# Start-up reordered: input, constant and norm-gain loads spread over two DMA issuers, gain transpose moved later on the tensor engine

A Trainium2 kernel in Tile, reviewed for correctness before it was run.

## The reference

~~~python
import math
import jax
import jax.numpy as jnp
from jax import lax
import numpy as np
D_MODEL = 1024
BATCH = 1
SEQ = 512
DEPTH = 1
N_HEADS_A = 8
HEAD_DIM = 64
WIDTH_A = N_HEADS_A * HEAD_DIM
KV_RANK = 128
IDX_HEADS = 8
IDX_DIM = 64
TOPK_MAX = 256
N_HEADS_B = 8
WIDTH_B = N_HEADS_B * HEAD_DIM
BLOCK_Q = 128
N_BUCKETS = 32
MAX_EXACT = N_BUCKETS // 2
MAX_DISTANCE = 128
ATTN_SCALE = HEAD_DIM ** -0.5
IDX_SCALE = (IDX_HEADS ** -0.5) * (IDX_DIM ** -0.5)
N_GROUPS = 4
EXPERTS_PER_GROUP = 8
N_EXPERTS = N_GROUPS * EXPERTS_PER_GROUP
D_EXPERT = 256
TOP_K_INNER = 2
PLE_DIM = 256
EPS = 1e-6
_COLS = [
    ("q_a", WIDTH_A),
    ("c_kv", KV_RANK),
    ("q_idx", IDX_HEADS * IDX_DIM),
    ("k_idx", IDX_DIM),
    ("w_idx", IDX_HEADS),
    ("qkv_b", 3 * WIDTH_B),
    ("gate_a", D_MODEL),
    ("gate_b", D_MODEL),
]
IN_COLS = sum(c for _, c in _COLS)
kernel_name = "hybrid_dsa_stickbreak_hmoe_block"
def _rmsnorm(x, g):
    xf = x.astype(jnp.float32)
    y = xf * lax.rsqrt(jnp.mean(xf * xf, axis=-1, keepdims=True) + EPS)
    return (y * g.astype(jnp.float32)).astype(x.dtype)
def _split_cols(proj):
    out = []
    start = 0
    for _, width in _COLS:
        out.append(proj[..., start:start + width])
        start += width
    return out
def _t5_bucket(dist):
    dist = jnp.maximum(dist, 0)
    d_f = jnp.maximum(dist, 1).astype(jnp.float32)
    large = MAX_EXACT + (jnp.log(d_f / MAX_EXACT) / math.log(MAX_DISTANCE / MAX_EXACT)
                         * (N_BUCKETS - MAX_EXACT)).astype(jnp.int32)
    large = jnp.minimum(large, N_BUCKETS - 1)
    return jnp.where(dist < MAX_EXACT, dist, large)
def _dsa_branch(q, c_kv, q_idx, k_idx, w_idx, w_uk, w_uv, rel_bias):
    b, s = q.shape[0], q.shape[1]
    n_sel = min(TOPK_MAX, s // 4)
    n_blocks = s // BLOCK_Q
    q_abs = jnp.einsum("bshd,hcd->bshc", q, w_uk)
    key_pos = jnp.arange(s, dtype=jnp.int32)
    gather = jax.vmap(lambda c, i: c[i])
    def block(i):
        start = i * BLOCK_Q
        t = start + jnp.arange(BLOCK_Q, dtype=jnp.int32)
        qa = lax.dynamic_slice_in_dim(q_abs, start, BLOCK_Q, axis=1)
        qi = lax.dynamic_slice_in_dim(q_idx, start, BLOCK_Q, axis=1)
        wi = lax.dynamic_slice_in_dim(w_idx, start, BLOCK_Q, axis=1).astype(jnp.float32)
        rel = jax.nn.relu(jnp.einsum("bqhe,bse->bqhs", qi, k_idx).astype(jnp.float32))
        score = jnp.einsum("bqhs,bqh->bqs", rel, wi)
        causal = key_pos[None, :] <= t[:, None]
        score = jnp.where(causal[None], score, -jnp.inf)
        _, idx = lax.top_k(score, n_sel)
        valid = idx <= t[None, :, None]
        c_sel = gather(c_kv, idx)
        logits = jnp.einsum("bqhc,bqkc->bhqk", qa, c_sel).astype(jnp.float32) * ATTN_SCALE
        bias = rel_bias[_t5_bucket(t[None, :, None] - idx)]
        logits = logits + jnp.transpose(bias, (0, 3, 1, 2)).astype(jnp.float32)
        logits = jnp.where(valid[:, None], logits, -jnp.inf)
        probs = jax.nn.softmax(logits, axis=-1).astype(c_sel.dtype)
        return jnp.einsum("bhqk,bqkc->bqhc", probs, c_sel)
    o = lax.map(block, jnp.arange(n_blocks, dtype=jnp.int32))
    o = jnp.moveaxis(o, 0, 1).reshape(b, s, N_HEADS_A, KV_RANK)
    return jnp.einsum("bshc,hcd->bshd", o, w_uv)
def _stick_breaking_branch(q, k, v):
    b, s = q.shape[0], q.shape[1]
    n_blocks = s // BLOCK_Q
    key_pos = jnp.arange(s, dtype=jnp.int32)
    def block(i):
        start = i * BLOCK_Q
        t = start + jnp.arange(BLOCK_Q, dtype=jnp.int32)
        qb = lax.dynamic_slice_in_dim(q, start, BLOCK_Q, axis=1)
        z = jnp.einsum("bqhd,bshd->bhqs", qb, k).astype(jnp.float32) * ATTN_SCALE
        mask = (key_pos[None, :] < t[:, None])[None, None]
        log_1m = jnp.where(mask, jax.nn.log_sigmoid(-z), 0.0)
        after = lax.cumsum(log_1m, axis=3, reverse=True) - log_1m
        log_a = jax.nn.log_sigmoid(z) + after
        a = jnp.where(mask, jnp.exp(log_a), 0.0).astype(v.dtype)
        return jnp.einsum("bhqs,bshd->bqhd", a, v)
    o = lax.map(block, jnp.arange(n_blocks, dtype=jnp.int32))
    return jnp.moveaxis(o, 0, 1).reshape(b, s, N_HEADS_B, HEAD_DIM)
def _hier_moe(h, w_r1, b_r1, w_r2, b_r2, w_gate, w_up, w_down):
    b, s, d = h.shape
    hf = h.reshape(b * s, d)
    n_tok = b * s
    g_logits = jnp.matmul(hf, w_r1).astype(jnp.float32) + b_r1.astype(jnp.float32)
    g_prob = jax.nn.softmax(g_logits, axis=-1)
    g_sel = jnp.argmax(g_logits, axis=-1)
    p_g = jnp.take_along_axis(g_prob, g_sel[:, None], axis=1)[:, 0]
    e_logits = jnp.einsum("nd,gde->nge", hf, w_r2).astype(jnp.float32) + b_r2.astype(jnp.float32)
    e_sel = jnp.take_along_axis(e_logits, g_sel[:, None, None], axis=1)[:, 0]
    top_v, top_i = lax.top_k(e_sel, TOP_K_INNER)
    w_inner = jax.nn.softmax(top_v, axis=-1)
    inner = jnp.sum(jax.nn.one_hot(top_i, EXPERTS_PER_GROUP, dtype=jnp.float32) * w_inner[..., None], axis=1)
    comb = (jax.nn.one_hot(g_sel, N_GROUPS, dtype=jnp.float32)[:, :, None]
            * inner[:, None, :] * p_g[:, None, None])
    comb = comb.reshape(n_tok, N_EXPERTS).astype(h.dtype)
    out = jnp.zeros_like(hf)
    for e in range(N_EXPERTS):
        hid = jax.nn.silu(jnp.matmul(hf, w_gate[e])) * jnp.matmul(hf, w_up[e])
        out = out + comb[:, e:e + 1] * jnp.matmul(hid, w_down[e])
    return out.reshape(b, s, d)
def setup_inputs(seed: int = 0) -> dict:
    key = jax.random.key(seed)
    ks = jax.random.split(key, 24)
    f32 = jnp.float32
    def nrm(k, shape, fan_in):
        return jax.random.normal(k, shape, f32) * (fan_in ** -0.5)
    def gain(k, shape):
        return 1.0 + 0.05 * jax.random.normal(k, shape, f32)
    return {
        "x": jax.random.normal(ks[0], (BATCH, SEQ, D_MODEL), f32),
        "p": jax.random.normal(ks[1], (DEPTH, BATCH, SEQ, PLE_DIM), f32),
        "attn_norm": gain(ks[2], (DEPTH, D_MODEL)),
        "w_in": nrm(ks[3], (DEPTH, D_MODEL, IN_COLS), D_MODEL),
        "kv_norm": gain(ks[4], (DEPTH, KV_RANK)),
        "w_uk": nrm(ks[5], (DEPTH, N_HEADS_A, KV_RANK, HEAD_DIM), KV_RANK),
        "w_uv": nrm(ks[6], (DEPTH, N_HEADS_A, KV_RANK, HEAD_DIM), KV_RANK),
        "rel_bias": 0.5 * jax.random.normal(ks[7], (N_BUCKETS, N_HEADS_A), f32),
        "w_branch_a": nrm(ks[8], (DEPTH, WIDTH_A, D_MODEL), WIDTH_A),
        "w_branch_b": nrm(ks[9], (DEPTH, WIDTH_B, D_MODEL), WIDTH_B),
        "w_out": nrm(ks[10], (DEPTH, D_MODEL, D_MODEL), D_MODEL),
        "ffn_norm": gain(ks[11], (DEPTH, D_MODEL)),
        "w_r1": nrm(ks[12], (DEPTH, D_MODEL, N_GROUPS), D_MODEL),
        "b_r1": 0.01 * jax.random.normal(ks[13], (DEPTH, N_GROUPS), f32),
        "w_r2": nrm(ks[14], (DEPTH, N_GROUPS, D_MODEL, EXPERTS_PER_GROUP), D_MODEL),
        "b_r2": 0.01 * jax.random.normal(ks[15], (DEPTH, N_GROUPS, EXPERTS_PER_GROUP), f32),
        "w_gate": nrm(ks[16], (DEPTH, N_EXPERTS, D_MODEL, D_EXPERT), D_MODEL),
        "w_up": nrm(ks[17], (DEPTH, N_EXPERTS, D_MODEL, D_EXPERT), D_MODEL),
        "w_down": nrm(ks[18], (DEPTH, N_EXPERTS, D_EXPERT, D_MODEL), D_EXPERT),
        "ple_norm": gain(ks[19], (DEPTH, D_MODEL)),
        "w_ple_gate": nrm(ks[20], (DEPTH, D_MODEL, D_MODEL), D_MODEL),
        "w_ple": nrm(ks[21], (DEPTH, PLE_DIM, D_MODEL), PLE_DIM),
        "final_norm": gain(ks[22], (D_MODEL,)),
    }
def reference(x, p, attn_norm, w_in, kv_norm, w_uk, w_uv, rel_bias, w_branch_a, w_branch_b,
              w_out, ffn_norm, w_r1, b_r1, w_r2, b_r2, w_gate, w_up, w_down,
              ple_norm, w_ple_gate, w_ple, final_norm):
    b, s, _ = x.shape
    for i in range(DEPTH):
        h = _rmsnorm(x, attn_norm[i])
        proj = jnp.matmul(h, w_in[i])
        q_a, c_kv, q_idx, k_idx, w_idx, qkv_b, gate_a, gate_b = _split_cols(proj)
        q_a = q_a.reshape(b, s, N_HEADS_A, HEAD_DIM)
        c_kv = _rmsnorm(c_kv, kv_norm[i])
        q_idx = q_idx.reshape(b, s, IDX_HEADS, IDX_DIM)
        w_idx = w_idx * IDX_SCALE
        q_b, k_b, v_b = jnp.split(qkv_b.reshape(b, s, 3, N_HEADS_B, HEAD_DIM), 3, axis=2)
        o_a = _dsa_branch(q_a, c_kv, q_idx, k_idx, w_idx, w_uk[i], w_uv[i], rel_bias)
        o_b = _stick_breaking_branch(q_b[:, :, 0], k_b[:, :, 0], v_b[:, :, 0])
        y_a = jnp.matmul(o_a.reshape(b, s, WIDTH_A), w_branch_a[i])
        y_b = jnp.matmul(o_b.reshape(b, s, WIDTH_B), w_branch_b[i])
        merged = jax.nn.sigmoid(gate_a) * y_a + jax.nn.sigmoid(gate_b) * y_b
        x = x + jnp.matmul(merged, w_out[i])
        h2 = _rmsnorm(x, ffn_norm[i])
        x = x + _hier_moe(h2, w_r1[i], b_r1[i], w_r2[i], b_r2[i], w_gate[i], w_up[i], w_down[i])
        h3 = _rmsnorm(x, ple_norm[i])
        x = x + jnp.matmul(p[i], w_ple[i]) * jax.nn.sigmoid(jnp.matmul(h3, w_ple_gate[i]))
    return _rmsnorm(x, final_norm)
_drawn_inputs = setup_inputs
def setup_inputs(seed=0):
    import zlib
    import numpy as np
    out = dict(_drawn_inputs(seed))
    spreads = {}
    factors = {'kv_norm': 3.131, 'b_r1': 8.0, 'b_r2': 6.96, 'ple_norm': 18.36}
    for name, (base, spread) in spreads.items():
        noise = np.random.default_rng([zlib.crc32(name.encode()), seed]).standard_normal(out[name].shape)
        drawn = base * np.exp(spread * noise) if base else spread * noise
        out[name] = jnp.asarray(drawn.astype(out[name].dtype))
    for name, factor in factors.items():
        out[name] = (out[name] * factor).astype(out[name].dtype)
    return out
~~~

## The kernel before

This version passed the check below.

Parts that the change does not touch are left out, as marked.

~~~python
import math
from contextlib import ExitStack
import numpy as np
import concourse.bass as bass
import concourse.tile as tile
from concourse import mybir
from concourse._compat import with_exitstack
F32 = mybir.dt.float32
F32R = mybir.dt.float32r
I32 = mybir.dt.int32
AF = mybir.ActivationFunctionType
ALU = mybir.AluOpType
AX = mybir.AxisListType
PSUM = bass.MemoryType.PSUM
DRAM = bass.MemoryType.DRAM
P = 128
S = 512
D = 1024
NT = S // P
KD = D // P
H = 8
HD = 64
EPS = 1e-6
NEG = -1.0e30
MASKED = -3.0e38
TAKEN = -3.4e38
N_SEL = 128
C_QA, C_CKV, C_QI, C_KI, C_WI = 0, 512, 640, 1152, 1216
C_QB, C_KB, C_VB, C_GA = 1224, 1736, 2248, 2760
# ... lines 30 to 34 left out
    c[:, 256:384] = (i[:, None] < i[None, :]).astype(np.float32)
    c[:, 384:896] = np.arange(512)[None, :]
    d = np.maximum(255 - np.arange(384), 0)
    big = 16 + np.floor(np.log(np.maximum(d, 1) / 16.0) / math.log(8.0) * 16 + 1e-9).astype(np.int64)
    bucket = np.where(d < 16, d, np.minimum(big, 31))
    c[:32, 896:1280] = (np.arange(32)[:, None] == bucket[None, :])
    return c
@with_exitstack
def hybrid_layer_kernel(ctx: ExitStack, tc: tile.TileContext, x, p, attn_norm, w_in, kv_norm, w_uk, w_uv,
                        rel_bias, w_branch_a, w_branch_b, w_out, ffn_norm, w_r1, b_r1, w_r2, b_r2,
                        w_gate, w_up, w_down, ple_norm, w_ple_gate, w_ple, final_norm, cst, out):
    nc = tc.nc
    cp = ctx.enter_context(tc.tile_pool(name="const", bufs=1))
    ps = ctx.enter_context(tc.tile_pool(name="ps", bufs=1, space=PSUM))
    dr = ctx.enter_context(tc.tile_pool(name="dr", bufs=1, space=DRAM))
    turn = {"pj": 0, "at": 0, "aa": 0}
    def bank(i, name):
        return ps.tile([P, S], F32, tag=f"bank{i}", bufs=1, name=name)
    def rotate(key, first, n, name):
        turn[key] += 1
        return bank(first + turn[key] % n, name)
    def pj(name):
        return rotate("pj", 0, 2, name)
    def at(name):
        return rotate("at", 2, 5, name)
    def aa(name):
        return rotate("aa", 5, 2, name)
    def ov(name):
        return bank(7, name)
    def mm3(o, lhs, rhs, first=True, last=True):
        nc.tensor.matmul(o, lhs[0], rhs[0], start=first, stop=False)
        nc.tensor.matmul(o, lhs[0], rhs[1], start=False, stop=False)
        nc.tensor.matmul(o, lhs[1], rhs[0], start=False, stop=last)
    V = nc.vector
    def pin(made):
        traced = list(nc.cur_bb.bb.instructions)
        at_ = next(i for i in reversed(range(len(traced))) if traced[i] is made.ins)
        prev = next((i for i in reversed(traced[:at_]) if i.engine == made.ins.engine
                     and not isinstance(i, mybir.InstRegisterMove)), None)
        if prev is not None:
            tc.add_manual_dep(made.ins, prev.name,
                              mybir.DependencyInfo(mybir.DependencyClass.NoSync, mybir.DependencyReason.DATA))
        return made
    nc.scalar.preload_act_table_set("natural_log_exp_and_others")
    xin = tc.alloc_tile_pool(name="xin", bufs=4, side="right")
    xs = []
    for t in range(NT):
        xt = xin.tile([P, D], F32, name="xt")
        nc.sync.dma_start(xt, x[0, t * P:(t + 1) * P, :])
        xs.append(xt)
    cst_sb = cp.tile([P, 640], F32, name="cst_sb")
    nc.scalar.dma_start(cst_sb[:, 0:128], cst[:, 0:128])
    norms = cp.tile([32, P], F32, name="norms")
    V.memset(norms, 0.0)
    nc.scalar.dma_start(norms[0:8, :], attn_norm[0].rearrange("(k p) -> k p", p=P))
    nc.scalar.dma_start(norms[8:16, :], ple_norm[0].rearrange("(k p) -> k p", p=P))
    nc.scalar.dma_start(norms[16:17, :], kv_norm)
    nc.scalar.dma_start(norms[24:32, :], ffn_norm[0].rearrange("(k p) -> k p", p=P))
    ident = cst_sb[:, 0:128]
    iota_t = cst_sb[:, 128:640]
    iota_f = cst_sb[:, 128:256]
    relb = cp.tile([32, H], F32, name="relb")
    negones = cp.tile([P, P], F32R, name="negones")
    V.memset(negones.bitcast(F32), -1.0)
    mhalf = cp.tile([P, 1], F32, name="mhalf")
    V.memset(mhalf, -0.5)
    gains = cp.tile([P, 32], F32, name="gains")
    negtri, strict_r, ones_r = [cp.tile([P, P], F32R, name=n) for n in ("negtri", "strict_r", "ones_r")]
    V.memset(ones_r.bitcast(F32), 1.0)
    def rstd_of(ss, dst, n, hold=lambda made: made):
        hold(V.tensor_scalar(dst, ss, 1.0 / n, EPS, op0=ALU.mult, op1=ALU.add))
        hold(nc.gpsimd.tensor_tensor(dst, dst, mhalf.to_broadcast([P, dst.shape[1]]), op=ALU.pow))
    def split(hi, lo, raw, on="act", gain=None, hold=lambda made: made):
        if on == "pool":
            hold(nc.gpsimd.tensor_scalar(hi, raw, 1.0 if gain is None else gain, 1.0, op0=ALU.mult, op1=ALU.mult))
        else:
            hold(nc.scalar.activation(hi, raw, AF.Copy, scale=1.0 if gain is None else gain))
        if gain is None:
            hold(V.tensor_sub(lo, raw, hi.bitcast(F32)))
        else:
            hold(V.scalar_tensor_tensor(lo, raw, gain, hi.bitcast(F32), op0=ALU.mult, op1=ALU.subtract))
    res = tc.alloc_tile_pool(name="res", bufs=1, reuse_waits="tile")
    prj = tc.alloc_tile_pool(name="prj", bufs=1, reuse_waits="tile")
    wpool = tc.alloc_tile_pool(name="wpool", bufs=1, reuse_waits="tile")
    AHEAD = 1
    def w_in_cols(c0, n=P, k0=0, nk=KD):
        return [(0, nk * n, dict(k=nk), w_in[0, k0 * P:(k0 + nk) * P, c0:c0 + n].rearrange("(k p) c -> p k c", p=P))]
    plan = {"ki": w_in_cols(C_KI, 72)}
    for c in range(4):
        plan["qi", c] = w_in_cols(C_QI + P * c)
    FILLS = ([("kb", 0), ("qb", 0)] + [("v", i) for i in range(4)] + [("kb", 1), ("qb", 1), ("ckv", 0),
             ("qa", 0), ("kb", 2), ("qb", 2), ("g", 0), ("uv", 0), ("g", 1), ("g", 2), ("kb", 3), ("qb", 3), ("qa", 1)]
             + [("g", i) for i in range(3, 6)] + [("qa", 2)] + [("g", i) for i in range(6, 9)] + [("qa", 3)]
             + [("g", i) for i in range(9, 16)])
    for f in FILLS:
        kind, i = f
        if kind == "v":
            plan[f] = w_in_cols(C_VB + 256 * (i // 2), 256, 4 * (i % 2), 4)
        elif kind == "uv":
            plan[f] = [(j * S, (j + 1) * S, dict(k=H), src[0].rearrange("h c d -> c h d"))
                       for j, src in enumerate((w_uk, w_uv))]
        else:
            c0 = {"kb": C_KB, "qb": C_QB, "qa": C_QA, "ckv": C_CKV, "g": C_GA}[kind]
            plan[f] = w_in_cols(c0 + P * i)
    for c in range(4):
        for b, src in ((1, w_branch_b), (0, w_branch_a)):
            plan["br", b, c] = [(0, 1024, dict(k=4), src[0, :, c * 256:(c + 1) * 256].rearrange("(k p) c -> p k c", p=P))]
    for nh in range(2):
        for kk in range(4):
            plan["wo", nh, kk] = [(0, 1024, dict(k=2), w_out[0, 2 * kk * P:2 * (kk + 1) * P, nh * S:(nh + 1) * S]
                                   .rearrange("(k p) c -> p k c", p=P))]
    w_keys = list(plan)
    w_ready = {}
    w_raw = {}
    w_pos = [0, 0]
    def w_load():
        key = w_keys[w_pos[0]]
        w_pos[0] += 1
        raw = wpool.tile([P, 1024], F32, tag="wraw", bufs=3, name="wraw")
        for lo_, hi_, kw, src in plan[key]:
            nc.sync.dma_start(raw[:, lo_:hi_].rearrange("p (k c) -> p k c", **kw), src)
        w_raw[key] = raw
    def w_split():
        key = w_keys[w_pos[1]]
        w_pos[1] += 1
        while w_pos[0] < min(w_pos[1] + 1, len(w_keys)):
            w_load()
        raw = w_raw.pop(key)
        n = plan[key][-1][1]
        if key[0] == "wo" and key[1] == 1:
            both = res.tile([P, 2, 1024], F32R, tag="o", bufs=4, name="wo1")
            hi, lo = both[:, 0, :], both[:, 1, :]
        else:
            hi = wpool.tile([P, 1024], F32R, tag="whi", bufs=2, name="whi")
            lo = wpool.tile([P, 1024], F32R, tag="wlo", bufs=2, name="wlo")
        split(hi[:, :n], lo[:, :n], raw[:, :n], on="pool", **(dict(hold=pin) if w_pos[1] <= 2 else {}))
        w_ready[key] = (hi[:, :n], lo[:, :n])
    def take(key, k=KD, ahead=AHEAD):
        want = w_keys.index(key)
        while w_pos[1] <= min(want + ahead, len(w_keys) - 1):
            w_split()
        return [a.rearrange("p (k c) -> p k c", k=k) for a in w_ready.pop(key)]
    os_ = [[res.tile([P, 4, S], F32R, tag="o", bufs=4, name=f"o{b}_{c}") for c in ("hi", "lo")] for b in "ab"]
    hT = [prj.tile([P, KD, S], F32R, tag="hT", bufs=2, name="hT_" + c) for c in ("hi", "lo")]
    gate_d = dr.tile([16, P, S], F32, name="gate_d")
    ctx.enter_context(tc.manual_schedule(engines={mybir.EngineType.PE}))
    gp_ = bank(1, "gains_ps")
    nc.tensor.transpose(gp_[:, :32], norms, ident[:32, :32])
    ss = cp.tile([P, 4], F32, name="ss1")
    for t in range(NT):
        xt = xs[t]
        junk = xin.tile([P, D], F32, tag="junk", name="junk", bufs=1)
        nc.scalar.activation(junk, xt, AF.Square, accum_out=ss[:, t:t + 1])
        rstd_of(ss[:, t:t + 1], ss[:, t:t + 1], D, pin)
        pin(V.tensor_scalar(xt, xt, ss[:, t:t + 1], None, op0=ALU.mult))
    pin(V.tensor_copy(gains, gp_[:, :32]))
    w_load()
    w_load()
    nc.scalar.dma_start(cst_sb[:, 128:], cst[:, 384:896])
    nc.scalar.dma_start(relb, rel_bias)
    kp = pj("kidx_ps")
    tps = [bank(b, "xT_ps") for b in (2, 3, 4, 5, 6, 7, 0)]
    def turn_x(t, k):
        nc.tensor.transpose(tps[k][:, t * P:(t + 1) * P], xs[t][:, k * P:(k + 1) * P], ident)
    for t in range(NT - 1):
        for k in range(len(tps)):
            turn_x(t, k)
    wki = take("ki", ahead=0)
    def split_x(k):
        turn_x(NT - 1, k)
        split(hT[0][:, k, :], hT[1][:, k, :], tps[k], gain=gains[:, k:k + 1], hold=pin)
    def key_index(k):
        mm3(kp[:72], [w[:, k, :] for w in wki], [a[:, k, :] for a in hT], first=k == 0, last=k == KD - 1)
    for k in range(KD - 1):
        split_x(k)
        if k == 3:
            w_split()
    key_index(0)
    key_index(1)
    tps.append(bank(2, "xT_ps"))
    for t in range(NT - 1):
        turn_x(t, KD - 1)
    split_x(KD - 1)
    for k in range(2, KD):
        key_index(k)
    xin.release()
    def proj_fm(key, dst, t0=0):
        w = take(key)
        for k in range(KD):
            mm3(dst[:, t0:], (w[0][:, k, :], w[1][:, k, :]), (hT[0][:, k, t0:], hT[1][:, k, t0:]),
                first=k == 0, last=k == KD - 1)
    att = tc.alloc_tile_pool(name="att", bufs=1)
    TMP, TMH = 18, 6
    def tmp(name, dt=F32):
        return att.tile([P, S], dt, tag="tmp", bufs=TMP, name=name)
    def tmpw(m, name, dt=F32):
        if m <= 256:
            return att.tile([P, 256], dt, tag="tmh", bufs=TMH, name=name)
        return tmp(name, dt)
    def stack_q(src, r0, t0=0):
        q = att.tile([P, S], F32R, tag="qs", bufs=4, name="qs")
        o0 = 64 - r0
        nc.scalar.activation(q[r0:r0 + 64, t0:], src[r0:r0 + 64, t0:], AF.Copy)
        V.tensor_sub(q[o0:o0 + 64, t0:], src[r0:r0 + 64, t0:], q[r0:r0 + 64, t0:].bitcast(F32))
        return q
    def stack_k(src, r0):
        k = att.tile([P, 2, S], F32R, tag="ks", bufs=3, name="ks")
        o0 = 64 - r0
        nc.scalar.activation(k[r0:r0 + 64, 0], src[r0:r0 + 64], AF.Copy)
        nc.scalar.activation(k[o0:o0 + 64, 0], src[r0:r0 + 64], AF.Copy)
        V.tensor_sub(k[r0:r0 + 64, 1], src[r0:r0 + 64], k[r0:r0 + 64, 0].bitcast(F32))
        V.tensor_sub(k[o0:o0 + 64, 1], src[r0:r0 + 64], k[r0:r0 + 64, 0].bitcast(F32))
        return k
    onehot = tmp("onehot")
    nc.scalar.dma_start(onehot[:32, :384], cst[:32, 896:1280])
    tri = tmp("tri")
    nc.scalar.dma_start(tri[:, :256], cst[:, 128:384])
    nc.scalar.activation(negtri, tri[:, 0:128], AF.Copy)
    nc.scalar.activation(strict_r, tri[:, 128:256], AF.Copy)
# ... lines 254 to 256 left out
    widx = att.tile([P, NT, H], F32, name="widx")
    work = {qb: att.tile([P, (qb + 1) * P], F32, name=f"work{qb}") for qb in range(4)}
# ... lines 259 to 262 left out
    def idx_score(c, qs):
        for hh in range(2):
            h = 2 * c + hh
            for qb in range(1, 4):
# ... lines 267 to 272 left out
                if h == 0:
                    V.tensor_scalar(work[qb], r[:, :n], widx[:, qb, h:h + 1], None, op0=ALU.mult)
                else:
                    V.scalar_tensor_tensor(work[qb], r[:, :n], widx[:, qb, h:h + 1], work[qb],
                                           op0=ALU.mult, op1=ALU.add)
    late = {}
    def f_t5():
# ... lines 280 to 285 left out
        rv_d = late["rv_d"] = dr.tile([P * H, 384], F32, name="rv_d")
        nc.sync.dma_start(rv_d.rearrange("(i q) m -> q i m", q=P), rvs[:, None, :384].to_broadcast([P, H, 384]))
    def f_t5_load():
        rv_d = late["rv_d"]
        t5 = late["t5"] = att.tile([P, H, 256], F32, name="t5")
        nc.sync.dma_start(t5, bass.AP(tensor=rv_d.tensor, offset=rv_d.offset + 127,
                                      ap=[[H * 384 - 1, P], [384, H], [1, 256]]))
    def index_weights():
        wp = pj("widx_ps")
        for t in range(NT):
            nc.tensor.transpose(wp[:, t * H:(t + 1) * H], widxT[64:72, t * P:(t + 1) * P], ident[64:72, 64:72])
        V.tensor_scalar(widx.rearrange("p t h -> p (t h)"), wp[:, :NT * H], (H ** -0.5) * (HD ** -0.5), None, op0=ALU.mult)
    qs0 = idx_proj(0)
# ... lines 299 to 307 left out
    def topk_rounds():
        for qb in range(1, 4):
            w = work[qb]
            d = w[:, qb * P:(qb + 1) * P]
            pin(nc.gpsimd.affine_select(
                d, d, pattern=[[-1, P]], compare_op=ALU.is_ge, fill=MASKED, base=0, channel_multiplier=1))
            for i in range(N_SEL // 8):
                top8 = att.tile([P, 8], F32, tag="top8", name="top8", bufs=2)
                pin(V.max(top8, w))
                V.match_replace(w, top8, w, TAKEN)
                if i == N_SEL // 8 - 1:
# ... lines 319 to 325 left out
    def fill(f):
        kind, i = f
        if kind in ("kb", "qb", "qa"):
            tag, sc = ("kpl", 1.0) if kind == "kb" else ("qpl", HD ** -0.5)
            pp = pj(kind + "_ps")
            proj_fm(f, pp)
            t = att.tile([P, S], F32, tag=tag, bufs=3 if kind == "kb" else 4, name=tag)
            nc.scalar.activation(t, pp, AF.Copy, scale=sc)
            heads[f] = t
        elif kind == "v":
            c, kh = i // 2, i % 2
            if i == 0:
                late["vb"] = att.tile([P, NT, S], F32, tag="v", bufs=2, name="vb")
# ... lines 339 to 353 left out
        elif kind == "ckv":
# ... lines 355 to 358 left out
            cT = late["cT"] = tmp("cT")
            V.tensor_scalar(cT, cps, gains[:, 16:17], None, op0=ALU.mult)
        elif kind == "uv":
            uhi, ulo = take(f, 2)
            uk = late["uk"] = att.tile([P, 2, S], F32R, name="uk")
            V.tensor_copy(uk[:, 0], uhi[:, 0])
            V.tensor_copy(uk[:, 1], ulo[:, 0])
            va = late["va"] = att.tile([P, NT, S], F32, tag="v", bufs=2, name="va")
            for t in range(NT):
                vp = pj("va_ps")
                mm3(vp, [c[:, t * P:(t + 1) * P] for c in late["cs"]], (uhi[:, 1], ulo[:, 1]))
                nc.scalar.activation(va[:, t, :], vp, AF.Copy)
        else:
            gp = pj("gate_ps")
            proj_fm(f, gp)
# ... lines 374 to 376 left out
    def ckv_norm():
# ... lines 378 to 380 left out
        rc = late["rc"] = att.tile([P, NT], F32, name="rc")
        rstd_of(sps[:, :NT], rc, P)
    def ckv_scale():
        rbp = pj("rb_ps")
        for t in range(NT):
            nc.tensor.transpose(rbp[:, t * P:(t + 1) * P], late["rc"][:, t:t + 1].to_broadcast([P, P]), ident)
        cT = late["cT"]
        V.tensor_mul(cT, cT, rbp)
# ... lines 389 to 392 left out
    BANK = {0: (0, 0), 1: (1, 0), 2: (2, 0), 3: (1, 384)}
    WID = {0: 512, 1: 512, 2: 256}
    ORDER = ((1, (1, 3)), (2, (2,)), (0, (0,)))
    hb = {}
    def strict_causal(t, b):
        if b == 1:
            ap = t.rearrange("p (a c) -> p a c", c=P)[:, 0:4:3, :]
            pat = [[0, 2], [1, P]]
        else:
            ap, pat = t[:, :P], [[1, P]]
        nc.gpsimd.affine_select(ap, ap, pattern=pat, compare_op=ALU.is_gt, fill=0.0, base=0, channel_multiplier=-1)
    def b_stack(h):
        hb[h] = {"qk": (stack_q(heads["qb", h // 2], 64 * (h % 2)), stack_k(heads["kb", h // 2], 64 * (h % 2)))}
    def b_z(h):
        q, k = hb[h]["qk"]
        zb, ts, sp = {}, {}, {}
        for b, js in ORDER:
            z = zb[b] = bank(2 + b, "z_ps")
            for j in js:
                n = (4 - j) * P
# ... lines 413 to 426 left out
        for b, _ in ORDER:
            m = WID[b]
            sp[b] = (tmpw(m, "sh", F32R), tmpw(m, "sl", F32R))
            split(sp[b][0], sp[b][1], ts[b], on="pool" if b == 0 else "act")
        hb[h].update(z=zb, sp=sp)
    def b_suffix(h):
        zb, sp = hb[h]["z"], hb[h]["sp"]
        av = hb[h]["av"] = {}
        for b, js in ((1, (3, 1)), (2, (2,)), (0, (0,))):
            z = zb[b]
            for j in js:
                c0, n = BANK[j][1], (4 - j) * P
                for i in range(j, 4):
                    si, ci = sp[BANK[i][0]], BANK[i][1]
                    m = (4 - i) * P
                    for part in range(2):
                        nc.tensor.matmul(z[:, c0 + (i - j) * P:c0 + n], negtri if i == j else negones,
                                         si[part][:, ci:ci + m], start=False, stop=(i == 3 and part == 1),
                                         skip_group_check=True)
# ... lines 446 to 465 left out
    def a_bias(u):
# ... lines 467 to 471 left out
        for h in (2 * pr, 2 * pr + 1):
            bm = tmp("bm")
            nc.gpsimd.tensor_tensor(bm[:, n - near:n], work[qb][:, n - near:n], t5[:, h, 256 - near:], op=ALU.add)
            if n > near:
                nc.gpsimd.tensor_scalar(bm[:, :n - near], work[qb][:, :n - near], t5[:, h, 0:1], 1.0,
                                        op0=ALU.add, op1=ALU.mult)
            ua[u].append(bm)
    def a_logits(u):
        pr, qb = u // 4, u % 4
        n = (qb + 1) * P
        pts = []
        for hh in range(2):
# ... lines 484 to 489 left out
            st = att.tile([P, 4], F32, tag="st", bufs=4, name="st")
# ... lines 491 to 495 left out
            V.tensor_scalar(pt[:, :n], pt[:, :n], st[:, 3:4], None, op0=ALU.mult)
            pts.append(pt)
        ua[u] = pts
    def a_turn(u):
        n = (u % 4 + 1) * P
        out_ = []
        for hh in range(2):
            tp = aa("pT_ps")
            for c in range(n // P):
                nc.tensor.transpose(tp[:, c * P:(c + 1) * P], ua[u][hh][:, c * P:(c + 1) * P], ident)
            ptT = tmp("ptT")
            if hh:
                V.tensor_copy(ptT[:, :n], tp[:, :n])
            else:
                nc.scalar.activation(ptT[:, :n], tp[:, :n], AF.Copy)
            out_.append(ptT)
        ua[u] = out_
    def a_out(u):
# ... lines 514 to 525 left out
    NF = len(FILLS)
    ZF = [3, 6, 10, 14, 18, 22, 25, 29]
    SF, UA = [z + 3 for z in ZF], [17 + u for u in range(16)]
    at_fill = {}
    def when(i, fn, *a):
        at_fill.setdefault(i, []).append((fn, a))
    i_ckv = FILLS.index(("ckv", 0))
    when(i_ckv + 2, ckv_norm)
# ... lines 534 to 551 left out
    for i in range(max(at_fill) + 1):
# ... lines 553 to 560 left out
        if i == 0:
            idx_score(3, idx_last)
        run_rounds(48 if i + 2 >= UA[0] else (3, 3, 3, 3, 4)[i % 5])
    att.release()
    br = tc.alloc_tile_pool(name="br", bufs=1, reuse_waits="tile")
    xp = tc.alloc_tile_pool(name="xp", bufs=1, side="right", reuse_waits="tile")
    x2 = xp.tile([P, NT, D], F32, name="x2")
    mwa = tc.alloc_tile_pool(name="mwa", bufs=1, side="right", reuse_waits="tile")
    NA, NC, NB = 2, 2, 3
    G, E = 4, 8
    NE, NPR = G * E, G * E // 2
    slots = {"a": (mwa, NA, "mw"), "p": (mwa, 1, "pw"), "e": (mwa, 1, "pe")}
    wq = {}
    NU = 3 * NPR
    loaded = [0]
    def slot(which, dt, name):
        pool, n, tag = slots[which]
        return pool.tile([P, 2, 2048], dt, tag=tag, bufs=n, name=name)
# ... lines 579 to 581 left out
    DEPTH = 3
    def queue_load(dma):
        if len(queue) >= DEPTH:
            tc.add_manual_dep(dma.ins, queue[-DEPTH].ins.name,
                              mybir.DependencyInfo(mybir.DependencyClass.Sync, mybir.DependencyReason.DATA))
        queue.append(dma)
    def load_experts(upto, after=()):
        while loaded[0] < min(upto, NU):
# ... lines 590 to 592 left out
            for j in range(2):
                if u < 2:
                    src = (w_gate, w_up)[j][0, 2 * i:2 * i + 2].rearrange("e (p k) f -> p e (k f)", k=KD)
                    load = nc.sync.dma_start(w_[:, j, :].rearrange("p (e c) -> p e c", e=2), src[:, :, u * D:(u + 1) * D])
                else:
                    load = nc.sync.dma_start(w_[:, j, :], w_down[0, 2 * i + j].rearrange("(p k) f -> p (k f)", k=2))
                queue_load(load)
                for a in after:
                    tc.add_manual_dep(load.ins, a.ins.name,
# ... lines 602 to 604 left out
    def ple_load():
        both = slot("p", F32, "wpe")
        ple["w"] = both[:, 0, :].rearrange("p (k d) -> p k d", k=2)
        queue_load(nc.sync.dma_start(ple["w"], w_ple[0].rearrange("(k p) d -> p k d", p=P)))
        ple["p"] = both[:, 1, :D].rearrange("p (t c) -> p t c", t=NT)
        ple["pT"] = both[:, 1, D:].rearrange("p (k t) -> p k t", k=2)
        queue_load(nc.sync.dma_start(ple["p"], p[0, 0].rearrange("(t p) c -> p t c", p=P)))
        ple["pe"] = slot("e", F32, "pe").rearrange("p a (b d) -> p (a b) d", b=2)
    def ple_turn():
        for k in range(2):
            tp = at("pT_ps2")
            for t in range(NT):
                nc.tensor.transpose(tp[:, t * P:(t + 1) * P], ple["p"][:, t, k * P:(k + 1) * P], ident)
            nc.scalar.activation(ple["pT"][:, k, :], tp, AF.Copy)
    def ple_part(t, nh):
# ... lines 620 to 624 left out
    mh, ml = [prj.tile([P, KD, S], F32R, tag="hT", bufs=2, name=n) for n in ("mh", "ml")]
    sgs = {}
    def load_gates(m):
        for b in range(2):
            sgs[b, m] = br.tile([P, S], F32, tag="sg", bufs=6, name="sg")
            nc.sync.dma_start(sgs[b, m], gate_d[8 * b + m])
    load_gates(0)
    load_gates(1)
    for c in range(4):
        prod = {}
        for b in (1, 0):
            ws = take(("br", b, c), 4)
            for g in range(2):
                m = 2 * c + g
                if b and m + 2 < KD:
                    load_gates(m + 2)
                yp = pj("y_ps") if b == 0 else at("y_ps")
                for k in range(4):
                    mm3(yp, [w_[:, k, g * P:(g + 1) * P] for w_ in ws], [o[:, k, :] for o in os_[b]],
# ... lines 644 to 651 left out
        if c == 0:
            nc.sync.dma_start(x2, x[0].rearrange("(t p) d -> p t d", p=P))
    gpm = cp.tile([P, KD], F32, name="gpm")
    nc.scalar.dma_start(gpm, ffn_norm[0].rearrange("(p k) -> p k", k=KD))
    wr = xp.tile([P, KD, 36], F32, name="wr")
    nc.scalar.dma_start(wr[:, :, 0:4], w_r1[0].rearrange("(k p) g -> p k g", p=P))
    for g in range(G):
        nc.scalar.dma_start(wr[:, :, 4 + 8 * g:12 + 8 * g], w_r2[0, g].rearrange("(k p) e -> p k e", p=P))
    rb = cp.tile([P, 36], F32, name="rb")
    nc.scalar.dma_start(rb[:, 0:4], b_r1.to_broadcast([P, 4]))
    nc.scalar.dma_start(rb[:, 4:36], b_r2[0].rearrange("g e -> (g e)")[None, :].to_broadcast([P, 32]))
    h2_d = dr.tile([S, D], F32, name="h2_d")
    ssh = cp.tile([P, 2, NT], F32, name="ssh")
# ... lines 665 to 669 left out
    def norm_h2(t):
# ... lines 671 to 673 left out
        h2 = xp.tile([P, D], F32, tag="xg", bufs=2, name="h2")
        V.tensor_scalar(h2, x2[:, t, :], s2, None, op0=ALU.mult)
        nc.sync.dma_start(h2_d[t * P:(t + 1) * P, :], h2)
    def turn_x2(t, nh):
        x2T = xp.tile([P, 4, P], F32, tag="xT", bufs=4, name="x2T")
        tp = at("x2T_ps")
        for k in range(4):
            nc.tensor.transpose(tp[:, k * P:(k + 1) * P], x2[:, t, (4 * nh + k) * P:(4 * nh + k + 1) * P], ident)
        flat = x2T.rearrange("p k t -> p (k t)")
        nc.scalar.activation(flat[:, :256], tp[:, :256], AF.Copy)
# ... lines 684 to 704 left out
    for t in range(NT):
        add_x2(accs[t], t, 0)
    pin(V.tensor_tensor(wr, wr, gains[:, 24:32, None].to_broadcast([P, KD, 36]), op=ALU.mult))
    w1 = [take(("wo", 1, kk), 2, 3 - kk) for kk in range(4)]
    br.release()
    wpool.release()
    mwc = tc.alloc_tile_pool(name="mwc", bufs=1, side="right", reuse_waits="tile")
# ... lines 712 to 714 left out
    lg = cp.tile([P, NT, 36], F32, name="lg")
# ... lines 716 to 737 left out
    mo = tc.alloc_tile_pool(name="mo", bufs=1, reuse_waits="tile")
    mwb = tc.alloc_tile_pool(name="mwb", bufs=1, reuse_waits="tile")
# ... lines 740 to 742 left out
    def sm(*shape):
        small[0] += 1
        return mo.tile([P, *shape], F32, name=f"sm{small[0]}")
    gl = lg[:, :, 0:G]
    el = lg[:, :, G:].rearrange("p t (g e) -> p t g e", g=G)
    iom = {n: cp.tile([P, n], F32, name=f"iom{n}") for n in (G, E)}
    for n in (G, E):
        pin(V.tensor_scalar(iom[n], iota_f[:, :n], float(-n), None, op0=ALU.add))
    tok = cp.tile([P, 2, NT], F32, name="tok")
    nc.gpsimd.iota(tok, pattern=[[0, 2], [P, NT]], base=1, channel_multiplier=1, allow_small_or_imprecise_dtypes=True)
# ... lines 753 to 773 left out
    CAP = 64
# ... lines 775 to 778 left out
    hits = mo.tile([P, NT, NE], F32R, name="hits")
# ... lines 780 to 812 left out
    vtok = mo.tile([P, 2 * NT, NPR], F32R, name="vtok")
# ... lines 814 to 818 left out
    for j in range(2 * NT):
        if j % 4 == 0:
            hot4 = mo.tile([P, 4, P], F32R, tag="y", bufs=4, name="hot4")
        hot = hot4[:, j % 4, :]
        V.tensor_scalar(hot, iota_f, pos[:, j:j + 1], None, op0=ALU.is_equal)
        nc.tensor.matmul(tabp[:, :NPR], hot, vtok[:, j, :], start=j == 0, stop=j == 2 * NT - 1)
        hots.append(hot)
    ple_part(2, 0)
    for j in range(2 * NT):
        nc.tensor.matmul(tabw[:, :NPR], hots[j].bitcast(F32), vcw[:, j, :], start=j == 0, stop=j == 2 * NT - 1)
    trow = mo.tile([P, NPR], I32, name="trow")
# ... lines 830 to 833 left out
    for i in range(2):
        g_ = xp.tile([P, D], F32, tag="xg", bufs=2, name=f"xg{i}")
        nc.gpsimd.memset(g_, 0.0)
        xg.append(g_)
    tokf, tab = sm(NPR), sm(2, NPR)
    V.tensor_scalar(tokf, tabp[:, :NPR], -1.0, None, op0=ALU.add)
# ... lines 840 to 842 left out
    cnti = mo.tile([P, 1], I32, name="cnti")
# ... lines 844 to 850 left out
    def pair_in(i):
# ... lines 852 to 858 left out
        for half in range(2):
            xT.append(xp.tile([P, 4, P], F32, tag="xT", bufs=4, name="xT"))
            tp = at("xg_ps")
            for k in range(4):
                nc.tensor.transpose(tp[:, k * P:(k + 1) * P], gk[:, 4 * half + k, :], ident)
            for k in range(4):
                kk = 4 * half + k
                nc.scalar.activation(xT[half][:, k, :], tp[:, k * P:(k + 1) * P], AF.Copy, scale=gpm[:, kk:kk + 1])
        hT_ = mo.tile([P, S], F32R, tag="hotT", bufs=2, name="hotT")
        V.tensor_scalar(hT_, iota_t, tokf[:, i:i + 1], None, op0=ALU.is_equal)
        st_[i].update(xT=xT, hot=hT_, y={})
    def pair_gu(i, between=None):
# ... lines 871 to 878 left out
        hid = mo.tile([P, 256], F32, tag="hid", bufs=2, name="hid")
# ... lines 880 to 882 left out
    def pair_hid(i):
        hk = st_[i]["hid"].rearrange("s (p k) -> s k p", k=2)
        tp = pj("hid_ps")
        for k in range(2):
            nc.tensor.transpose(tp[:, k * P:(k + 1) * P], hk[:, k, :], ident)
        hidT = mo.tile([P, 2, P], F32, tag="hidT", bufs=2, name="hidT")
        V.tensor_copy(hidT.rearrange("p k t -> p (k t)"), tp[:, :256])
        st_[i]["hidT"] = hidT
    def pair_down(i, halves=(0, 1)):
        hidT = st_[i]["hidT"]
        w = tab[:, 1, i:i + 1]
        for nh in halves:
# ... lines 895 to 899 left out
            y = [mo.tile([P, S], F32R, tag="y", bufs=4, name="y" + c) for c in "hl"]
# ... lines 901 to 911 left out
    def overflow():
        most = nc.values_load(cnti[0:1, 0:1], min_val=0, max_val=2 * S)
        with tc.If(most > CAP):
# ... lines 915 to 923 left out
            for t in range(NT):
                hr_ = fw[:, 0, :]
                nc.sync.dma_start(hr_, h2_d[t * P:(t + 1) * P, :])
                hrk = hr_.rearrange("s (p k) -> s k p", k=KD)
                for k in range(KD):
                    tp = at("of_ps")
                    nc.tensor.transpose(tp[:, :P], hrk[:, k, :], ident)
                    V.tensor_scalar(hT2[:, k, :], tp[:, :P], gpm[:, k:k + 1], None, op0=ALU.mult)
                with tc.For_i(0, NE, 1) as ei:
                    yps = [at("ofy") for _ in range(2)]
                    for f in range(2):
                        for w_, src in zip(fws, (w_gate, w_up)):
                            nc.sync.dma_start(w_, src[0, bass.ds(ei, 1)].rearrange("o (p k) f -> p (o k) f", k=KD)
                                              [:, :, f * P:(f + 1) * P])
                        nc.sync.dma_start(wd_, w_down[0, bass.ds(ei, 1)].rearrange("o (k p) d -> p (o k) d", p=P)[:, f, :])
                        pp = [at("ofg"), ov("ofu")]
                        for b in range(2):
# ... lines 941 to 943 left out
                        fh = mo.tile([P, 2, P], F32, tag="hidT", bufs=2, name="fh")[:, 0, :]
# ... lines 945 to 956 left out
    def load_wpg(nh):
        graw[nh] = slot("pa"[nh], F32, "wgraw").rearrange("p a (k c) -> p (a k) c", c=S)
        for j in range(2):
            queue_load(nc.sync.dma_start(graw[nh][:, 4 * j:4 * j + 4, :],
                                         w_ple_gate[0, 4 * j * P:4 * (j + 1) * P, nh * S:(nh + 1) * S]
                                         .rearrange("(k p) c -> p k c", p=P)))
    def split_wpg(nh, j, where):
        unit = slot(where, F32R, "wpg")
        for k in range(4 * j, 4 * j + 4):
            hi, lo = [unit[:, i, (k % 4) * S:(k % 4 + 1) * S] for i in range(2)]
            raw, g = graw[nh][:, k, :], gains[:, 8 + k:9 + k]
            nc.gpsimd.tensor_scalar(raw, raw, g, 1.0, op0=ALU.mult, op1=ALU.mult)
            (pin if nh else lambda made: made)(nc.scalar.activation(hi, raw, AF.Copy))
            nc.gpsimd.tensor_tensor(lo, raw, hi.bitcast(F32), op=ALU.subtract)
            wpg[k, nh] = (hi, lo)
    ss3 = sm(5, NT)
    h3t = {}
    def turn_h3(t):
        xt = x2[:, t, :]
        if t % 2 == 0:
            ple["h3T"] = slot("c", F32R, "h3T")
        hs = h3t[t] = ple["h3T"][:, t % 2, :].rearrange("p (a k t) -> p a k t", a=2, k=KD)
        for half in range(2):
            tp = at("h3_ps")
            for k in range(4):
                kk = 4 * half + k
                nc.tensor.transpose(tp[:, k * P:(k + 1) * P], xt[:, kk * P:(kk + 1) * P], ident)
            hi, lo = [hs[:, i, 4 * half:4 * half + 4, :].rearrange("p k t -> p (k t)") for i in range(2)]
            nc.scalar.activation(hi, tp, AF.Copy)
            pin(V.tensor_sub(lo, tp, hi.bitcast(F32)))
        s3 = ss3[:, 0, t:t + 1]
        junk = xp.tile([P, D], F32, tag="xg", bufs=2, name="junk3")
        nc.scalar.activation(junk, xt, AF.Square, accum_out=s3)
        rstd_of(s3, s3, D)
    ready = []
    def finish():
        t = ready.pop(0)
        cuts = (slice(0, S), slice(S, S + 256), slice(S + 256, D)) if t == NT - 1 else (slice(0, S), slice(S, D))
        xt, s3 = x2[:, t, :], ss3[:, 1, t:t + 1]
        for n, c in enumerate(cuts):
            if n == 2:
                pin(V.scalar_tensor_tensor(xt[:, c], xt[:, c], s3, fin[:, c], op0=ALU.mult, op1=ALU.mult))
            elif n:
                pin(V.tensor_scalar(xt[:, c], xt[:, c], s3, None, op0=ALU.mult))
            else:
                nc.scalar.activation(xt[:, c], xt[:, c], AF.Copy, scale=s3)
            nc.sync.dma_start(out[0, t * P:(t + 1) * P, c], xt[:, c])
    def gate_x3(t, nh):
        xt = x2[:, t, :]
        s3 = ss3[:, 1, t:t + 1]
        last_ = t == NT - 1 and nh
        for n, w in ((0, 256), (256, 256)) if last_ else ((0, S),):
# ... lines 1009 to 1013 left out
            y = xp.tile([P, S], F32, tag="xT", bufs=4, name="sg3")[:, :w]
            nc.scalar.activation(y, gp, AF.Sigmoid, scale=ss3[:, 0, t:t + 1])
            pin(V.tensor_mul(y, y, ple["pe"][:, t, c]))
            pin(V.tensor_add(xt[:, c], xt[:, c], y))
            part = ss3[:, 2, t:t + 1] if nh or n else s3
            if n:
                pin(V.tensor_tensor_reduce(out=y, in0=xt[:, c], in1=xt[:, c], scale=1.0, scalar=0.0, op0=ALU.mult,
                                           op1=ALU.add, accum_out=part))
            else:
                nc.scalar.activation(y, xt[:, c], AF.Square, accum_out=part)
                nc.gpsimd.tensor_tensor(xt[:, c], xt[:, c], fin[:, c], op=ALU.mult)
            if ready:
                finish()
            if nh == 0 or last_ and n == 0:
                V.tensor_scalar(s3, s3 if nh == 0 else part, 1.0 / D, EPS if nh == 0 else s3, op0=ALU.mult, op1=ALU.add)
        if nh:
            pin(V.tensor_scalar(s3, part, 1.0 / D, s3, op0=ALU.mult, op1=ALU.add))
            nc.gpsimd.tensor_tensor(s3, s3, mhalf, op=ALU.pow)
            ready.append(t)
    last = NPR - 1
    pair_in(0)
    load_experts(NA + NC + NB, [st_[0]["in"]])
    for i in range(NPR):
# ... lines 1037 to 1039 left out
        if i == last:
            load_wpg(1)
        pair_gu(i, overflow if i == last else None)
        if i + 1 < NPR:
            pair_in(i + 1)
# ... lines 1045 to 1058 left out
    pair_down(last, (1,))
    pin(nc.scalar.preload_act_table_set("sigmoid_and_others"))
    fin = xp.tile([P, D], F32, tag="xg", bufs=2, name="fin")
    queue_load(nc.sync.dma_start(fin, final_norm[None, :].to_broadcast([P, D])))
    pair_out(last, 0, (0, 1, 2))
    pair_out(last, 1, (0, 1))
# ... lines 1065 to 1081 left out
_INS = ["x", "p", "attn_norm", "w_in", "kv_norm", "w_uk", "w_uv", "rel_bias", "w_branch_a", "w_branch_b", "w_out",
        "ffn_norm", "w_r1", "b_r1", "w_r2", "b_r2", "w_gate", "w_up", "w_down", "ple_norm", "w_ple_gate", "w_ple",
        "final_norm"]
_OUTS = [((1, 512, 1024), "float32")]
def kernel(**inputs):
# ... lines 1087 to 1093 left out
    for name in _INS + ["consts"]:
        a = host_consts() if name == "consts" else _np.ascontiguousarray(inputs[name])
        arrays[f"in_{name}_dram"] = a
        args.append(nc.dram_tensor(f"in_{name}_dram", a.shape, _mybir.dt.from_np(a.dtype), kind="ExternalInput").ap())
    for i, (shape, dtype) in enumerate(_OUTS):
        dt = _mybir.dt.from_np(_np.dtype(dtype))
        args.append(nc.dram_tensor(f"out_{i}_dram", shape, dt, kind="ExternalOutput").ap())
# ... lines 1101 to 1106 left out
~~~

## The change

The change shortens the kernel's opening. The four x tiles are loaded alternately from the sync and scalar queues, and the identity constant goes out behind the first scalar x load, so the first square, scale and transposes can start sooner. The small norm-gain loads follow x on sync, and the transpose of the gains is placed after the first 21 x transposes, so the in-order tensor engine does not wait for the gains before it turns x. The gains are still ready before the first split that multiplies by them.

~~~diff
--- before.py
+++ after.py
@@ -76,21 +76,20 @@
                               mybir.DependencyInfo(mybir.DependencyClass.NoSync, mybir.DependencyReason.DATA))
         return made
     nc.scalar.preload_act_table_set("natural_log_exp_and_others")
     xin = tc.alloc_tile_pool(name="xin", bufs=4, side="right")
-    xs = []
+    xs = [xin.tile([P, D], F32, name="xt") for _ in range(NT)]
+    cst_sb = cp.tile([P, 640], F32, name="cst_sb")
     for t in range(NT):
-        xt = xin.tile([P, D], F32, name="xt")
-        nc.sync.dma_start(xt, x[0, t * P:(t + 1) * P, :])
-        xs.append(xt)
-    cst_sb = cp.tile([P, 640], F32, name="cst_sb")
-    nc.scalar.dma_start(cst_sb[:, 0:128], cst[:, 0:128])
+        (nc.scalar if t % 2 else nc.sync).dma_start(xs[t], x[0, t * P:(t + 1) * P, :])
+        if t == 1:
+            nc.scalar.dma_start(cst_sb[:, 0:128], cst[:, 0:128])
     norms = cp.tile([32, P], F32, name="norms")
     V.memset(norms, 0.0)
-    nc.scalar.dma_start(norms[0:8, :], attn_norm[0].rearrange("(k p) -> k p", p=P))
-    nc.scalar.dma_start(norms[8:16, :], ple_norm[0].rearrange("(k p) -> k p", p=P))
-    nc.scalar.dma_start(norms[16:17, :], kv_norm)
-    nc.scalar.dma_start(norms[24:32, :], ffn_norm[0].rearrange("(k p) -> k p", p=P))
+    nc.sync.dma_start(norms[0:8, :], attn_norm[0].rearrange("(k p) -> k p", p=P))
+    nc.sync.dma_start(norms[8:16, :], ple_norm[0].rearrange("(k p) -> k p", p=P))
+    nc.sync.dma_start(norms[16:17, :], kv_norm)
+    nc.sync.dma_start(norms[24:32, :], ffn_norm[0].rearrange("(k p) -> k p", p=P))
     ident = cst_sb[:, 0:128]
     iota_t = cst_sb[:, 128:640]
     iota_f = cst_sb[:, 128:256]
     relb = cp.tile([32, H], F32, name="relb")
@@ -177,18 +176,15 @@
     os_ = [[res.tile([P, 4, S], F32R, tag="o", bufs=4, name=f"o{b}_{c}") for c in ("hi", "lo")] for b in "ab"]
     hT = [prj.tile([P, KD, S], F32R, tag="hT", bufs=2, name="hT_" + c) for c in ("hi", "lo")]
     gate_d = dr.tile([16, P, S], F32, name="gate_d")
     ctx.enter_context(tc.manual_schedule(engines={mybir.EngineType.PE}))
-    gp_ = bank(1, "gains_ps")
-    nc.tensor.transpose(gp_[:, :32], norms, ident[:32, :32])
     ss = cp.tile([P, 4], F32, name="ss1")
     for t in range(NT):
         xt = xs[t]
         junk = xin.tile([P, D], F32, tag="junk", name="junk", bufs=1)
         nc.scalar.activation(junk, xt, AF.Square, accum_out=ss[:, t:t + 1])
         rstd_of(ss[:, t:t + 1], ss[:, t:t + 1], D, pin)
         pin(V.tensor_scalar(xt, xt, ss[:, t:t + 1], None, op0=ALU.mult))
-    pin(V.tensor_copy(gains, gp_[:, :32]))
     w_load()
     w_load()
     nc.scalar.dma_start(cst_sb[:, 128:], cst[:, 384:896])
     nc.scalar.dma_start(relb, rel_bias)
@@ -198,8 +194,11 @@
         nc.tensor.transpose(tps[k][:, t * P:(t + 1) * P], xs[t][:, k * P:(k + 1) * P], ident)
     for t in range(NT - 1):
         for k in range(len(tps)):
             turn_x(t, k)
+    gp_ = bank(1, "gains_ps")
+    nc.tensor.transpose(gp_[:, :32], norms, ident[:32, :32])
+    pin(V.tensor_copy(gains, gp_[:, :32]))
     wki = take("ki", ahead=0)
     def split_x(k):
         turn_x(NT - 1, k)
         split(hT[0][:, k, :], hT[1][:, k, :], tps[k], gain=gains[:, k:k + 1], hold=pin)
~~~

## The check

The check is the build for the chip, then a run in the instruction-level simulator with its race detector on. The run must end, and the outputs must be finite and agree with the reference within bounds. The ways it can end:

A. it passes
B. a data race: two accesses to the same memory (SBUF, PSUM or DRAM) that nothing orders, a PSUM bank conflict among them
C. a semaphore race: a wait that different increments can meet, or an increment or clear that is not ordered with a wait and can change what the wait sees
D. deadlock or hang: instructions wait on each other for ever, whether the build finds the cycle, the simulator stops, or the run times out
E. NaN or inf turns up in an output or on the way
F. wrong values: finite, but they differ from the reference by more than the check allows
G. a read of memory that was never written or still holds another tile's data, or an access out of bounds
H. the build refuses the kernel: no space, an operand or instruction that the hardware rules do not allow, or a check of the builder such as low-precision accumulation
I. the chip stops the program with an error

## The review, before the run

**PSUM bank 1: the place that deserves the least trust.** `kp = pj("kidx_ps")` raises `turn["pj"]` to 1 and takes `0 + 1 % 2`, which is bank 1. `gp_ = bank(1, "gains_ps")` has the same one-slot tag. Before the change `gp_` was created first; now `kp` is created first and `gp_` second.

If slots were given at the `tile()` call, `kp` would hold the bank at least until `key_index(7)`. `gp_` would then wait for `kp`, `kp` for the splits, and the splits for `gains`, which is a cycle. Slots are given at the first write, however. `kp` is first written in `key_index(0)`, after all seven `split_x(k)` calls. `gp_` is written and read before `take("ki", ahead=0)`. The slot order is therefore `gp_`, then `kp`, as before. `kp` waits for the release of `gp_`, which needs only the transpose and `tensor_copy(gains, ...)`.

**Cycle check over engines.** PE is manually scheduled:
- 21 transposes for t = 0..2;
- the gains transpose;
- seven transposes for t = 3;
- key index steps 0 and 1, then the rest.

Vector is pinned: the scale of `xs[3]`, the copy of `gains`, the low part of the `ki` weights, then the x splits. The copy of `gains` waits for PE up to the gains transpose. That needs only `xs[0..2]` scaled (earlier on Vector), `norms` and `ident`. The scale of `xs[3]` does not wait for PE. No cycle.

**Pins.** `pin` looks for the previous traced instruction on the same engine. Only PE instructions, sync loads and scalar-issued loads lie between the old and new places of the `gains` copy. Its predecessor is still the `xs[3]` scale, and the `ki` low-part subtraction still follows the copy. ACT's first pinned split still follows the `relb` load.

**Other banks.** `tps` uses banks 2 to 7 and 0, seven distinct tags, none of them bank 1. The eighth x tile reuses bank 2 after split 0 reads it, as before. While Vector reads bank 1, PE writes the t = 3 transposes elsewhere; `key_index(0)` must wait for the bank's release. `kp` opens with `start=True`, so written-bits left by the gains transpose do not matter.

**x tiles.** `xs` now makes four tiles before any is written. All carry `name="xt"` in a pool with `bufs=4`, so four slots serve four tiles. The comprehension gives an explicit name, as `negtri, strict_r, ones_r` already does. Each tile has one load, and Tile orders Square, in-place scale and transpose behind it, whichever queue issued it.

**norms.** `V.memset(norms, 0.0)` covers all 32 rows, so rows 17 to 23 are defined. Four loads write disjoint rows 0–7, 8–15, 16 and 24–31 after the memset. Moving them to sync changes only the issuer; they are plain fp32 copies. Sync waits for a Vector memset that depends on nothing, so later weight loads cannot be stuck behind it. The gains transpose waits for all four loads.

**Constants.** `cst_sb[:, 0:128]` is loaded once and is the only part the early transposes read. `cst_sb[:, 128:]` is loaded later as before.

**gains.** The copy precedes the first `gain=gains[:, k:k + 1]` use in program order. No use lies between the old and new places.

**Semaphores.** There are no hand-written increments or waits here. Both queues were already used under Tile.

**Space and numerics.** Shapes, dtypes and pool sizes are unchanged. The same arithmetic is applied to the same bytes, so top-k choices and routing should not move.

Chances: A 93%, B 1%, C 0.5%, D 3%, E 0.5%, F 0.5%, G 0.5%, H 0.5%, I 0.5%.

Forecast: A

## The result

The version passed the check. It also gave the right result on a Trainium2 chip.

## Which parts matter

Each of these was run through the same check:

- the change without its part at lines 80 to 92 (from `xs = []`) of the kernel before: passed the check
- the change without its part at lines 181 to 182 (from `gp_ = bank(1, "gains_ps")`) of the kernel before: passed the check

## Why

The slot of bank 1 decides the case. `kp = pj("kidx_ps")` takes bank 1, and `gp_ = bank(1, "gains_ps")` asks for the same one-slot tag. After the change the `tile()` call for `kp` comes first in code order.

A tile gets its slot at its first write. The first write of `gp_` is its transpose, which precedes `take("ki", ahead=0)`. The first write of `kp` is in `key_index(0)`, after the loop `for k in range(KD - 1):` has issued seven `split_x(k)` calls. So `gp_` holds bank 1 first, and `kp` is the later waiter. `gp_` is released once `pin(V.tensor_copy(gains, gp_[:, :32]))` has read it. That copy needs nothing from `kp`, so no cycle closes.

The tensor engine keeps code order under `tc.manual_schedule`. It issues 21 transposes (three x tiles by seven columns), the gains transpose, and the seven transposes of the last x tile with the splits beside them. Then come `key_index(0)` and `key_index(1)`. The 21 transposes use banks 2 to 7 and 0, so none touches bank 1.

On the vector engine the pinned copy still follows the scaling of the last x tile. No other vector instruction is traced between the copy's old and new places. That scaling waits for a load and a statistic, not for a transpose.

`gains` is written before its first reader, `gain=gains[:, k:k + 1]` in `split_x(0)`. `norms` is complete before the transpose: the memset covers all 32 rows, and four loads then fill disjoint row ranges. Moving them from `nc.scalar` to `nc.sync` changes the issuer and their place among the loads, not the bytes they write, and Tile still generates the waits.

The four x tiles share `name="xt"` in a pool with `bufs=4`, so making all of them before the first load still fits the four slots. Each has one load, and its Square, scale and transposes depend on that load whichever queue issued it.

Small slips would have broken or stalled this; none of these was run:
- With the gains block after the seven splits, each split would read `gains` before any write.
- With `key_index(0)` ahead of the gains transpose, the later `gp_` would wait for `kp`. `kp` is released only after `key_index(7)`, which stands behind that transpose on the tensor engine. That is a deadlock over the slot.
- With five x tiles made before any use in the four slots, the fifth could not be written until one was released.

The two partial runs agree. Without the load part, the moved transpose passed, so the new order of `kp` and `gp_` holds without the new loads. Without the removal of the early gains transpose, the check also passed. Read literally, that version writes two gains tiles on bank 1, the first of them never read, both before `kp` is first written.

No run separates the move of the norm loads to sync from the alternation of the x loads, and no run shows whether the opening became shorter. Lines left out of the listing were not touched by the change, so their behaviour rests on the version before having passed.

## On a chip

The result states that this version also gave the right result on a Trainium2 chip. The Trainium skill's DMA page says that loads issued from the sync and scalar queues run on the same 16 DMA engines and interleave, so the split of the loads can save only issue time. No timing from the chip is shown.

## The review in hindsight

The forecast was right. The deciding step was the one on bank 1: the review computed that `pj("kidx_ps")` lands on bank 1, saw that the two `tile()` calls had swapped, and then compared first writes: "The slot order is therefore `gp_`, then `kp`, as before." The passing run without the load part supports it, since that run keeps the swap.

The engine-by-engine cycle check and the check of the pin's predecessor covered the tensor and vector engines, where the moved instructions run. The remark that sync's later weight loads cannot be stuck behind the memset was also worth making, because the norm loads moved in front of them on that queue.

## What to carry to other kernels

When a change moves a small PSUM user past another tile of the same one-slot tag, compare the order of their first writes, not of their `tile()` calls. Then check that the earlier holder can be released without anything the later one produces. When an instruction is moved on an engine kept in code order, list that engine's instructions afresh and confirm that every consumer of its result comes later. Moving plain loads between issuing queues under Tile needs a check that each tile is still fully written before its first read; here both the whole change and the version without the load part passed.
